# Layer of differential and windowed attention, gated convolution, merge, output projection

A Trainium2 kernel in raw Bass, and a series of changes to it. Each change is traced through the code, then its result is given.

The sync queue streams weight units through three `raw` slots; the scalar engine writes the high part of each unit, the vector engine the low part, and the tensor engine multiplies the parts in three products. Eight heads each produce three result tiles, stored to `y_dram` by the scalar queue, and sixteen merged blocks then combine three gates with three branch products. In the first merged block twelve `y` items join the weight ring and fill `y_hi` and `y_lo`; in the last one eight `m` items replace all but the last row of `act_hi` and `act_lo` for the output projection, and that row comes from `merged`. The scopes `c0`, `c1`, `c2` and `c3` start at the same base, so tensors of successive phases share bytes. Ring positions counted in `raw_in`, `hi_done` and `lo_done`, weight units counted in `pe_used`, and store counts in `y_stored` and `m_stored`, order the queues.

## The inputs

The reference program's inputs, by name, type and shape:

~~~text
x: float32 [1, 512, 2048]
norm_g: float32 [1, 2048]
w_in: float32 [1, 2048, 24576]
gate_b: float32 [1, 6144]
lambda_q1: float32 [1, 64]
lambda_k1: float32 [1, 64]
lambda_q2: float32 [1, 64]
lambda_k2: float32 [1, 64]
subln_g: float32 [1, 128]
conv_w: float32 [1, 3, 1024]
w_branch_a: float32 [1, 1024, 2048]
w_branch_b: float32 [1, 1024, 2048]
w_branch_c: float32 [1, 1024, 2048]
w_out: float32 [1, 2048, 2048]
final_g: float32 [2048]
~~~

## The kernel

This version passes the check below. Parts that the changes do not touch are left out, as marked.

~~~python
import math
from contextlib import ExitStack
import concourse.bass as bass
from concourse import mybir
P = 128
D = 2048
T = 512
KT = D // P
HEADS = 8
HU = 8 * P
RING = 3
NBLK1, NBLK2, NBLK3 = 18, 6, 16
NHU1, NHU2 = 36, 9
W1 = HEADS * NHU1
W2 = KT * NHU2
W3 = 2 * NBLK3
LAM_INIT = 0.8 - 0.6 * math.exp(-0.3 * 0)
EPS = 1e-6
FAR = 1e30
SCALE_A = 64 ** -0.5
SCALE_B = 128 ** -0.5
C_MA, C_M0, C_M12, C_ID, C_ONE, C_SL = 0, 512, 512 + 515, 1283, 1283 + 128, 1283 + 256
C_END = C_SL + 4 * HEADS
S_G, S_GB, S_SUB, S_CONV, S_FG = 0, 16, 64, 65, 89
S_END = 105
Y_ITEMS = [2, 2, 2, 2, 2, 1, 1, 0, 0]
M_ITEMS = [0, 0, 0, 0, 2, 2, 2, 2, 0]
N_Y, N_M = 12, 8
AQ, AK, AV, AZ, Q0, K0, Q1, K1, Q2, K2, V0, V1, V2, BZ, CB, CC, CX, CZ = range(NBLK1)
def first_merged_ring():
    ticks, y = [], 0
    for t in range(NHU2):
        items = [("y", y + m) for m in range(Y_ITEMS[t])]
        y += Y_ITEMS[t]
        ticks.append(items + [("w", W1 + RING + t)])
    return ticks
def last_merged_ring():
    ticks, m = [], 0
    for t in range(NHU2):
        ticks.append([("w", W1 + (KT - 1) * NHU2 + RING + t)] + [("m", m + x) for x in range(M_ITEMS[t])])
        m += M_ITEMS[t]
    return ticks
R_FIRST = W1 + RING
R_LAST = W1 + N_Y + (KT - 1) * NHU2 + RING
PLACE = {x: R_FIRST + n for n, x in enumerate(x for tick in first_merged_ring() for x in tick)}
PLACE |= {x: R_LAST + n for n, x in enumerate(x for tick in last_merged_ring() for x in tick)}
R_OUT = R_LAST + NHU2 + N_M
SPLIT = [AQ, AK, Q0, K0]
STAGED = SPLIT + [AV, V0, V1, V2]
TURN_P, TURN_V = [5, 8, 11, 14], [7, 10, 13]
TURN_SPLIT = [0, 1, 2, 3, 4, 5, 7, 8, 11, 14]
SPLIT_AT = (0, 8, 10)
FIRST_UNITS = [(0, 0), (1, 0), (0, 1), (1, 1)]
X_LOADS = [(0, 1), (1, 1)] + [(k, 2) for k in range(2, KT, 2)]
SQ_VECTOR, SQ_SCALAR = [9, 10], list(range(11, KT))
SQ_POOL = [k for k in range(KT) if k not in SQ_VECTOR + SQ_SCALAR]
X_ADDS = len(SQ_VECTOR + SQ_SCALAR)
BY_POOL = [3, 7, 11, 15]
BY_VECTOR = [k for k in range(KT) if k not in BY_POOL]
def program(nc, wst, x_t, cols_d, lam_d, const_d, out_d):
    f32, f32r = mybir.dt.float32, mybir.dt.float32r
    ALU, ACT, AX = mybir.AluOpType, mybir.ActivationFunctionType, mybir.AxisListType
    y_dram = nc.dram_tensor("y_dram", (3 * HEADS, P, T), f32, kind="Internal").ap()
    m_dram = nc.dram_tensor("m_dram", (KT, P, T), f32, kind="Internal").ap()
    with ExitStack() as ctx:
        def sb_in(c):
            return lambda name, shape, dt=f32: c.enter_context(nc.sbuf_tensor(name, shape, dt))
        def sem(name):
            return ctx.enter_context(nc.semaphore(name))
        sb = sb_in(ctx)
        act_hi, act_lo = sb("act_hi", [P, KT, T], f32r), sb("act_lo", [P, KT, T], f32r)
        raw = [sb(f"raw{i}", [P, HU]) for i in range(RING)]
        w_hi = [sb(f"w_hi{i}", [P, HU], f32r) for i in range(RING)]
        w_lo = [sb(f"w_lo{i}", [P, HU], f32r) for i in range(RING)]
        rstd = sb("rstd", [P, T])
        cols = sb("cols", [P, S_END])
        eps = sb("eps", [P, 1])
        lam_col = sb("lam_col", [P, 1])
        gsub = sb("gsub", [P, 1])
        ones = sb("ones", [P, P])
        ident = sb("ident", [P, P])
        with ExitStack() as c1:
            s1 = sb_in(c1)
            y_b, y_a = s1("y_b", [P, T]), s1("y_a", [P, T])
            y_c = y_b
            masks = s1("masks", [P, C_ID])
            slopes = s1("slopes", [P, 4 * HEADS])
            slope = s1("slope", [P, 4])
            taps = s1("taps", [P, 3])
            lam_in = s1("lam_in", [1, 4 * 64])
            lam_w = s1("lam_w", [1, 2 * 64])
            lam_s = s1("lam_s", [1, 8])
            nmax, sums, rsum = s1("nmax", [P, 2]), s1("sums", [P, 2]), s1("rsum", [P, 2])
            small_words = 2 * T + C_ID + 4 * HEADS + 7 + 6 * 64 + 8 + 6 + 64
            stage = [s1(f"stage{n}", [P, T]) for n in range(2)]
            z = s1("z", [P, T])
            cb, cc, cx = s1("cb", [P, T]), s1("cc", [P, T]), s1("cx", [P, T])
            blk = {b: stage[b % 2] for b in STAGED} | {AZ: z, BZ: z, CZ: z, CB: cb, CC: cc, CX: cx}
            for b in (Q1, K1, Q2, K2):
                blk[b] = s1(f"qk{b}", [P, T])
            qk_hi = {b: s1(f"qk_hi{b}", [P, T], f32r) for b in SPLIT}
            qk_lo = {b: s1(f"qk_lo{b}", [P, T], f32r) for b in SPLIT}
            v_hi, v_lo = s1("v_hi", [P, 4, P], f32r), s1("v_lo", [P, 4, P], f32r)
            v_g = {g: s1(f"v_g{g}", [P, 4, P]) for g in (1, 2)}
            pt_hi, pt_lo = s1("pt_hi", [P, 16 * P], f32r), s1("pt_lo", [P, 16 * P], f32r)
            pt_g = s1("pt_g", [P, 2, 4, P])
            sq_hi, sq_lo = s1("sq_hi", [P, T], f32r), s1("sq_lo", [P, T], f32r)
            ones_r = s1("ones_r", [P, P], f32r)
            th, tmp_a, o_a = s1("th", [P, T]), s1("tmp_a", [P, T]), s1("o_a", [P, T])
            sq_a, inv_a = th, tmp_a
            sc, pr = s1("sc", [P, 2 * T]), s1("pr", [P, 6 * P])
            u = s1("u", [P, T + 2])
            sc_a = sc[:, :].rearrange("p (m q) -> p m q", m=2)
            pt_a = [t[:, :].rearrange("p (n q) -> p n q", n=4) for t in (pt_hi, pt_lo)]
            pt_b = [t[:, :].rearrange("p (n c b) -> p n c b", n=4, c=4) for t in (pt_hi, pt_lo)]
        with ExitStack() as c0:
            s0 = sb_in(c0)
            s0("below", [P, small_words])
            x_raw = s0("x_raw", [P, KT, T])
            xacc, xacc_pool = s0("xacc", [P, T]), s0("xacc_pool", [P, T])
        with ExitStack() as c2:
            s2 = sb_in(c2)
            gate = [s2(f"gate{b}", [P, T]) for b in range(3)]
            merged = s2("merged", [P, T])
            y_hi, y_lo = s2("y_hi", [P, 3 * HEADS, T], f32r), s2("y_lo", [P, 3 * HEADS, T], f32r)
        with ExitStack() as c3:
            s3 = sb_in(c3)
            s3("kept", [P, 4 * T])
            res = s3("res", [P, KT, T])
            rsq = [s3(f"rsq{i}", [P, T]) for i in range(RING)]
            racc = s3("racc", [P, T])
            frstd = s3("frstd", [P, T])
            fcol = s3("fcol", [P, 4])
        pb = [ctx.enter_context(nc.psum_tensor(f"proj{i}", [P, T], f32)) for i in range(RING)]
        sc_ps = [ctx.enter_context(nc.psum_tensor(f"sc_ps{i}", [P, T], f32)) for i in range(2)]
        tr_ps = [ctx.enter_context(nc.psum_tensor(f"tr_ps{i}", [P, T], f32)) for i in range(2)]
        o_ps = ctx.enter_context(nc.psum_tensor("o_ps", [P, T], f32))
        cols_in, lam_ones_in, const_in = sem("cols_in"), sem("lam_ones_in"), sem("const_in")
        x_in = [sem(f"x_in{i}") for i in range(len(X_LOADS))]
        res_in = sem("res_in")
        raw_in = [sem(f"raw_in{i}") for i in range(RING)]
        y_stored = [sem(f"y_stored{b}") for b in range(3)]
        m_stored = sem("m_stored")
        out_stored = sem("out_stored")
        hi_done, lo_done, pe_used = sem("hi_done"), sem("lo_done"), sem("pe_used")
        evac_done = sem("evac_done")
        xh_done, xl_done = sem("xh_done"), sem("xl_done")
        xsq_done, xacc_add, ss_done, std_done = sem("xsq_done"), sem("xacc_add"), sem("ss_done"), sem("std_done")
        pool_sq, pool_add = sem("pool_sq"), sem("pool_add")
        sq_split = sem("sq_split")
        qh_done, ql_done, t_hi = sem("qh_done"), sem("ql_done"), sem("t_hi")
        m15_hi, m15_lo = sem("m15_hi"), sem("m15_lo")
        lam_sum, lam_exp, lam_set, lam_bc = sem("lam_sum"), sem("lam_exp"), sem("lam_set"), sem("lam_bc")
        s_ready, s_free = sem("s_ready"), sem("s_free")
        t_ready, t_free = sem("t_ready"), sem("t_free")
        o_ready, o_free = sem("o_ready"), sem("o_free")
        biased, exp_done, p_ready = sem("biased"), sem("exp_done"), sem("p_ready")
        th_ready, sq_ready, sd_ready, y_ready = sem("th_ready"), sem("sq_ready"), sem("sd_ready"), sem("y_ready")
        gate_done, m_ready = sem("gate_done"), sem("m_ready")
        rsq_done, racc_done, rg_done = sem("rsq_done"), sem("racc_done"), sem("rg_done")
        fcol_done, frstd_ps, frstd_done, fin_ready = sem("fcol_done"), sem("frstd_ps"), sem("frstd_done"), sem("fin_ready")
        fin_pool = sem("fin_pool")
        dve_step = sem("dve_step")
        block = ctx.enter_context(nc.Block())
        def natural(ap):
            return ap
        def by_class(ap):
            return ap.rearrange("p (b c) -> p c b", c=4)
        def as_class(ap):
            return ap.rearrange("p (c b) -> p c b", c=4)
        @block.sync
        def _(sp):
            def load_w(slot, n):
                src = wst[n, :, :] if isinstance(n, int) else wst[bass.ds(n, 1), :, :].rearrange("o p f -> p (o f)")
                sp.dma_start(raw[slot][:, :], src).then_inc(raw_in[slot], 16)
            def load_pair(slot, dram, item):
                sp.dma_start(raw[slot][:, :].rearrange("p (t q) -> p t q", t=2),
                             dram[2 * item:2 * item + 2, :, :].rearrange("t p q -> p t q")).then_inc(raw_in[slot], 16)
            sp.dma_start(cols[:, :], cols_d).then_inc(cols_in, 16)
            for g, (k, n) in enumerate(X_LOADS):
                if k in SPLIT_AT:
                    load_w(SPLIT_AT.index(k), SPLIT_AT.index(k))
                sp.dma_start(x_raw[:, k:k + n, :], x_t[k:k + n, :, :].rearrange("k p t -> p k t")).then_inc(x_in[g], 16)
            sp.dma_start(masks[:, :], const_d[:, 0:C_ID]).then_inc(const_in, 16)
            sp.dma_start(ident[:, :], const_d[:, C_ID:C_ID + P]).then_inc(const_in, 16)
            sp.dma_start(slopes[:, :], const_d[:, C_SL:C_END]).then_inc(const_in, 16)
            with sp.Fori(1, W1 // RING + 1) as i:
                for s in range(RING):
                    sp.wait_ge(lo_done, RING * i + s - RING + 1)
                    load_w(s, RING * i + s)
            for b in range(2):
                sp.wait_ge(y_stored[b], 16 * (HEADS + 1))
            r = W1 + RING
            for kind, n in [x for tick in first_merged_ring() for x in tick]:
                sp.wait_ge(lo_done, r - RING + 1)
                if kind == "y":
                    if n == N_Y - 1:
                        sp.wait_ge(y_stored[2], 16 * (HEADS + 1))
                    load_pair(r % RING, y_dram, n)
                else:
                    load_w(r % RING, n)
                r += 1
            n0 = W1 + NHU2 + RING
            with sp.Fori(0, (KT - 2) * NHU2 // RING) as i:
                for s in range(RING):
                    sp.wait_ge(lo_done, RING * i + (r + s - RING + 1))
                    load_w((r + s) % RING, RING * i + (n0 + s))
            r += (KT - 2) * NHU2
            for kind, n in [x for tick in last_merged_ring() for x in tick]:
                sp.wait_ge(lo_done, r - RING + 1)
                if kind == "m" and n < N_M - 1:
                    sp.wait_ge(m_stored, 16 * (2 * n + 3))
                    load_pair(r % RING, m_dram, n)
                elif kind == "m":
                    sp.wait_ge(m_stored, 16 * KT)
                    sp.dma_start(raw[r % RING][:, 0:T], m_dram[KT - 2, :, :]).then_inc(raw_in[r % RING], 16)
                else:
                    load_w(r % RING, n)
                r += 1
            n0 = W1 + W2 + RING
            left = W3 - RING
            with sp.Fori(0, left // RING) as i:
                for s in range(RING):
                    sp.wait_ge(lo_done, RING * i + (r + s - RING + 1))
                    load_w((r + s) % RING, RING * i + (n0 + s))
            for s in range(left - left % RING, left):
                sp.wait_ge(lo_done, r + s - RING + 1)
# ... lines 228 to 245 left out
            def add_squares(m, s):
                pool.wait_ge(rsq_done, 3 * m + (2 + s))
                pool.wait_ge(racc_done, 3 * m + (1 + s))
                nc.gpsimd.tensor_tensor(racc[:, :], racc[:, :], rsq[(1 + s) % RING][:, :], ALU.add).then_inc(racc_done, 1)
# ... lines 250 to 258 left out
        def _(pe):
            pe.sem_inc(pe_used, RING)
            def three(out, w_h, w_l, a_h, a_l, first, last):
                nc.tensor.matmul(out, w_h, a_h, start=first, stop=False)
                nc.tensor.matmul(out, w_h, a_l, start=False, stop=False)
                return nc.tensor.matmul(out, w_l, a_h, start=False, stop=last)
            def multiply(bank, slot, m_hi, m_lo, k0, first, last, fresh=False):
                for k in range(8):
                    if fresh:
                        pe.wait_ge(xl_done, k0 + k + 1)
                    ws = slice(k * P, (k + 1) * P)
                    end = three(pb[bank][:, :], w_hi[slot][:, ws], w_lo[slot][:, ws], m_hi[:, k0 + k, :],
                                m_lo[:, k0 + k, :], first and k == 0, last and k == 7)
                end.then_inc(pe_used, 1)
            def scaled(i, b):
                pe.wait_ge(evac_done, NBLK1 * i + (RING + b + 1))
            def split_ready(i, b):
                pe.wait_ge(ql_done, len(SPLIT) * i + (SPLIT.index(b) + 1))
# ... lines 277 to 286 left out
            def turn(i, idx, tiles):
                pe.wait_ge(t_free, 16 * i + (idx + 1))
                for n, tile in enumerate(tiles):
                    end = nc.tensor.transpose(tr_ps[idx % 2][:, n * P:(n + 1) * P], tile, ident[:, :])
                end.then_inc(t_ready, 1)
            def probs_a(i, q):
                pe.wait_ge(p_ready, 8 * i + (q + 1))
                turn(i, 1 + q, [pr[:, n * P:(n + 1) * P] for n in range(q + 1)])
            def values_a(i):
                pe.wait_ge(t_free, 16 * i + (2 + 5))
                pe.wait_ge(o_free, 2 * i + 1)
                for n in range(4):
                    end = three(o_ps[:, n * P:T], v_hi[:, n, :], v_lo[:, n, :], pt_a[0][:, n, n * P:T],
                                pt_a[1][:, n, n * P:T], n == 0, n == 3)
                end.then_inc(o_ready, 1)
            def squares_a(i):
                pe.wait_ge(sq_split, i + 1)
                pe.wait_ge(s_free, 9 * i + 5)
                nc.tensor.matmul(sc_ps[0][:, :], ones_r[:, :], sq_hi[:, :], start=True, stop=False)
                nc.tensor.matmul(sc_ps[0][:, :], ones_r[:, :], sq_lo[:, :], start=False, stop=True).then_inc(s_ready, 1)
# ... lines 307 to 317 left out
            def probs_b(i, c):
                pe.wait_ge(p_ready, 8 * i + (5 + c))
                turn(i, TURN_P[c], [pr[:, n * P:(n + 1) * P] for n in range(4)])
                turn(i, TURN_P[c] + 1, [pr[:, n * P:(n + 1) * P] for n in range(4, 6)])
# ... lines 322 to 333 left out
            def quarter(tile):
                return [tile[:, n * P:(n + 1) * P] for n in range(4)]
# ... lines 336 to 381 left out
            blocks(0, 2)
            with pe.Fori(1, HEADS) as i:
                blocks(i, 0)
            def merge_block(evac, ready, y_needed=(0, 0, 0)):
# ... lines 386 to 390 left out
                for b in range(3):
# ... lines 392 to 395 left out
                    multiply(b, (6 + b) % RING, y_hi, y_lo, 8 * b, True, True)
            evac0 = NBLK1 * HEADS
            merge_block(evac0, [W1 + t + 1 if t < RING else PLACE["w", W1 + t] + 1 for t in range(NHU2)],
                        [PLACE["y", 4 * b + 3] + 1 for b in range(3)])
            with pe.Fori(1, KT - 1) as j:
                merge_block(NBLK2 * j + evac0, [NHU2 * j + (W1 + N_Y + t + 1) for t in range(NHU2)])
            n_last = W1 + (KT - 1) * NHU2
            merge_block(NBLK2 * (KT - 1) + evac0,
                        [n_last + N_Y + t + 1 if t < RING else PLACE["w", n_last + t] + 1 for t in range(NHU2)])
            evac0 += NBLK2 * KT
            n0 = W1 + W2
            def out_block(bank, slot, evac, ready):
                pe.wait_ge(evac_done, evac + 1)
                for half in range(2):
                    for sem_, value in ready[half]:
                        pe.wait_ge(sem_, value)
                    multiply(bank, (slot + half) % RING, act_hi, act_lo, 8 * half, half == 0, half == 1)
            out_block(0, 0, evac0, [[(lo_done, PLACE["w", n0] + 1), (lo_done, PLACE["m", 3] + 1)],
                                    [(lo_done, PLACE["w", n0 + 1] + 1), (lo_done, PLACE["m", 7] + 1), (m15_lo, 1)]])
            def out_round(m):
                for s in range(3):
                    at = [R_OUT + 2 * s + half for half in range(2)]
                    ready = [[(lo_done, 6 * m + x)] for x in at]
                    out_block((1 + s) % RING, (2 + 2 * s) % RING, 3 * m + (evac0 + 1 + s), ready)
# ... lines 420 to 436 left out
        def _(act):
# ... lines 438 to 440 left out
            for b in range(3):
                act.sem_inc(y_stored[b], 16)
            act.sem_inc(m_stored, 16)
            def split_hi(slot_raw, slot_w, used, loads):
                act.wait_ge(raw_in[slot_raw], 16 * loads)
                act.wait_ge(pe_used, used)
                nc.scalar.activation(w_hi[slot_w][:, :], raw[slot_raw][:, :], ACT.Copy).then_inc(hi_done, 1)
            def split_hi_pair(slot_raw, dst, item, loads):
                act.wait_ge(raw_in[slot_raw], 16 * loads)
                nc.scalar.activation(dst[:, 2 * item:2 * item + 2, :].rearrange("p t q -> p (t q)"),
                                     raw[slot_raw][:, :], ACT.Copy).then_inc(hi_done, 1)
            def split_1(i, t):
                split_hi(t % RING, t % RING, NHU1 * i + (t + RING + 1), (NHU1 // RING) * i + (t // RING + 2))
            def square_x(k):
                act.wait_ge(xl_done, k + 1)
                nc.scalar.activation(x_raw[:, k, :], x_raw[:, k, :], ACT.Square).then_inc(xsq_done, 1)
# ... lines 457 to 469 left out
            def root_of_mean():
                act.wait_ge(ss_done, 1)
                nc.scalar.activation(rstd[:, :], o_ps[:, :], ACT.Sqrt, scale=1.0 / D, bias=eps[:, :]).then_inc(std_done, 1)
            def exps(i, idx, tile, spans, scale):
                act.wait_ge(biased, 8 * i + (idx + 1))
                for m, (lo, hi) in enumerate(spans):
                    end = nc.scalar.activation(tile[:, lo:hi], tile[:, lo:hi], ACT.Exp, scale=scale,
                                               bias=nmax[:, m:m + 1], accum_out=sums[:, m:m + 1])
                end.then_inc(exp_done, 1)
            def turned(i, idx, dst, n):
                assert idx in TURN_SPLIT
                act.wait_ge(t_ready, 16 * i + (idx + 1))
                nc.scalar.activation(dst, tr_ps[idx % 2][:, 0:n * P].rearrange("p (n q) -> p n q", n=n),
                                     ACT.Copy).then_inc(t_hi, 1)
            def split_block(i, w):
                act.wait_ge(evac_done, NBLK1 * i + (RING + w + 1))
                nc.scalar.activation(qk_hi[w][:, :], blk[w][:, :], ACT.Copy).then_inc(qh_done, 1)
            def tanh_half(i, w):
                act.wait_ge(evac_done, NBLK1 * i + (RING + w + 1))
                nc.scalar.activation(th[:, :], blk[w][:, :], ACT.Tanh, scale=0.5).then_inc(th_ready, 1)
            def store_y(i, b, tile):
                act.dma_start(y_dram[bass.ds(i + HEADS * b, 1), :, :].rearrange("o p q -> p (o q)"), tile[:, :]).then_inc(y_stored[b], 16)
            def head(i):
                fresh = isinstance(i, int)
                for w in range(NBLK1):
# ... lines 495 to 528 left out
                    if w == 9:
                        act.wait_ge(y_ready, 2 * i + 1)
                        store_y(i, 0, y_a)
                    if w == 15:
                        act.wait_ge(o_free, 2 * i + 3)
                        store_y(i, 1, y_b)
                    if w == CZ:
                        act.wait_ge(y_ready, 2 * i + 2)
                        store_y(i, 2, y_c)
            head(0)
            with act.Fori(1, HEADS) as i:
                head(i)
            def tanh_gate(done, b, col):
                act.wait_ge(evac_done, done)
                nc.scalar.activation(gate[b][:, :], gate[b][:, :], ACT.Tanh, scale=0.5, bias=col).then_inc(gate_done, 1)
            evac0 = NBLK1 * HEADS + RING
            r = W1 + RING
            for t, tick in enumerate(first_merged_ring()):
# ... lines 547 to 587 left out
            def split_3(m, t):
                a, b = r + 2 + t, n + 2 + t
                split_hi(a % RING, b % RING, 6 * m + (b + 1), 2 * m + (a // RING + 1))
            def square_out(evac, k, s, rounds):
# ... lines 592 to 601 left out
                nc.scalar.activation(x_k, x_k, ACT.Copy, scale=g_k).then_inc(rg_done, 1)
            evac1 = NBLK1 * HEADS + NBLK2 * KT + RING
            for t in range(2):
                a, b = r + t, n + t
                split_hi(a % RING, b % RING, b + 1, a // RING + 1)
            square_out(evac1 + 1, 0, 0, None)
            def out_round(m, splits):
                for s in range(3):
                    for half in range(2):
                        if 2 * s + half < splits:
                            split_3(m, 2 * s + half)
                    k = 3 * m + (1 + s)
                    square_out(3 * m + (evac1 + 2 + s), k, (1 + s) % RING,
                               None if isinstance(m, int) and k < RING else 3 * m + (s - 1))
# ... lines 616 to 627 left out
        def _(dve):
            steps = {"base": 0, "n": 0, "i": 0, "per": 0}
            def link(ins):
                steps["n"] += 1
                ins.then_inc(dve_step, 1)
                done = steps["base"] + steps["n"]
                dve.wait_ge(dve_step, steps["per"] * steps["i"] + done if steps["per"] else done)
            def enter(i, per):
                steps.update(i=i, per=per, base=steps["base"] + steps["n"], n=0)
            def leave(count):
                assert steps["n"] == steps["per"], steps
                steps.update(base=steps["base"] + steps["per"] * count, n=0, i=0, per=0)
# ... lines 640 to 645 left out
            def split_lo(slot_raw, slot_w, hi):
                dve.wait_ge(hi_done, hi)
                tt(w_lo[slot_w][:, :], raw[slot_raw][:, :], w_hi[slot_w][:, :].bitcast(f32), ALU.subtract).then_inc(lo_done, 1)
            def split_lo_pair(slot_raw, lo, hi_part, item, hi):
                dve.wait_ge(hi_done, hi)
                tt(lo[:, 2 * item:2 * item + 2, :].rearrange("p t q -> p (t q)"), raw[slot_raw][:, :],
                   hi_part[:, 2 * item:2 * item + 2, :].rearrange("p t q -> p (t q)").bitcast(f32), ALU.subtract).then_inc(lo_done, 1)
            def split_1(i, t):
                split_lo(t % RING, t % RING, NHU1 * i + (t + RING + 1))
            def x_low(k):
                dve.wait_ge(xh_done, k + 1)
                stt(act_lo[:, k, :], x_raw[:, k, :], cols[:, S_G + k:S_G + k + 1], act_hi[:, k, :].bitcast(f32),
                    ALU.mult, ALU.subtract).then_inc(xl_done, 1)
# ... lines 659 to 691 left out
            def reciprocal_root():
                dve.wait_ge(std_done, 1)
                nc.vector.memset(u[:, 0:2], 0.0)
                nc.vector.tensor_copy(ones_r[:, :], ones[:, :])
                link(nc.vector.reciprocal(rstd[:, :], rstd[:, :]))
                dve.wait_ge(lam_bc, 1)
                nc.vector.tensor_copy(lam_col[:, :], tr_ps[0][:, 0:1])
# ... lines 699 to 718 left out
            def norm_a(i, q):
                n = P * (q + 1)
                dve.wait_ge(exp_done, 8 * i + (q + 1))
                link(nc.vector.reciprocal(rsum[:, :], sums[:, :]))
                link(tt(rsum[:, 1:2], rsum[:, 1:2], lam_col[:, :], ALU.mult))
                link(ts(tmp_a[:, 0:n], sc_a[:, 1, 0:n], rsum[:, 1:2], None, ALU.mult))
                stt(pr[:, 0:n], sc_a[:, 0, 0:n], rsum[:, 0:1], tmp_a[:, 0:n], ALU.mult, ALU.subtract).then_inc(p_ready, 1)
# ... lines 726 to 738 left out
            def norm_b(i, c):
                dve.wait_ge(exp_done, 8 * i + (5 + c))
                link(nc.vector.reciprocal(rsum[:, 0:1], sums[:, 0:1]))
                ts(pr[:, :], sc[:, 0:6 * P], rsum[:, 0:1], None, ALU.mult).then_inc(p_ready, 1)
            def turned(i, idx, hi_part, dst, n):
                dve.wait_ge(t_hi, len(TURN_SPLIT) * i + (TURN_SPLIT.index(idx) + 1))
                tt(dst, tr_ps[idx % 2][:, 0:n * P].rearrange("p (n q) -> p n q", n=n), hi_part.bitcast(f32),
                   ALU.subtract).then_inc(t_free, 1)
            def turned_whole(i, idx, dst, n):
                dve.wait_ge(t_ready, 16 * i + (idx + 1))
                nc.vector.tensor_copy(dst, tr_ps[idx % 2][:, 0:n * P].rearrange("p (n q) -> p n q", n=n)).then_inc(t_free, 1)
            def split_block(i, w):
                dve.wait_ge(qh_done, len(SPLIT) * i + (SPLIT.index(w) + 1))
                tt(qk_lo[w][:, :], blk[w][:, :], qk_hi[w][:, :].bitcast(f32), ALU.subtract).then_inc(ql_done, 1)
            def silu(i, idx, w):
                dve.wait_ge(th_ready, 3 * i + (idx + 1))
                link(stt(blk[w][:, :], th[:, :], 1.0, blk[w][:, :], ALU.add, ALU.mult))
            def head(i):
                fresh = isinstance(i, int)
                link(nc.vector.tensor_copy(slope[:, :], slopes[:, bass.ds(4 * i, 4)]))
                link(nc.vector.tensor_copy(taps[:, :], cols[:, bass.ds(3 * i + S_CONV, 3)]))
                for w in range(NBLK1):
                    if 3 <= w < 7:
                        norm_a(i, w - 3)
                    if 11 <= w < 15:
                        norm_b(i, w - 11)
                    if not (fresh and w < 2):
                        split_1(i, 2 * w)
                    if fresh and w == 0:
                        split_1(i, 1)
                        split_1(i, 2)
                        reciprocal_root()
                    if w == 4:
                        silu(i, 0, AZ)
                    if w == 12:
                        turned(i, TURN_V[0], v_hi[:, :, :], v_lo[:, :, :], 4)
                    if w in (13, 14):
                        turned_whole(i, TURN_V[w - 12], v_g[w - 12][:, :, :], 4)
                    if w == 14:
                        silu(i, 1, BZ)
                    if w == 9:
                        dve.wait_ge(sd_ready, i + 1)
                        link(nc.vector.reciprocal(inv_a[:, :], inv_a[:, :]))
                        link(stt(o_a[:, :], o_a[:, :], gsub[:, :], inv_a[:, :], ALU.mult, ALU.mult))
                        dve.wait_ge(y_stored[0], 16 * i + 16)
                        stt(y_a[:, :], o_a[:, :], 0.5, blk[AZ][:, :], ALU.mult, ALU.mult).then_inc(y_ready, 1)
                    scale_block(i, w)
                    if not (fresh and w == 0):
                        split_1(i, 2 * w + 1)
                    if w in SPLIT:
                        split_block(i, w)
                    if 2 <= w < 6:
                        bias_a(i, w - 2)
                    if 10 <= w < 14:
                        bias_b(i, w - 10)
                    if w == 3:
                        turned(i, 0, v_hi[:, :, :], v_lo[:, :, :], 4)
                    if 3 <= w < 7:
                        q = w - 3
                        turned(i, 1 + q, *[t[:, 0:q + 1, q * P:(q + 1) * P] for t in pt_a], q + 1)
                    if 11 <= w < 15:
                        c = w - 11
                        turned(i, TURN_P[c], *[t[:, :, c, :] for t in pt_b], 4)
                        turned_whole(i, TURN_P[c] + 1, pt_g[:, :, c, :], 2)
                    if w == 7:
                        dve.wait_ge(o_ready, 2 * i + 1)
                        nc.vector.tensor_copy(o_a[:, :], o_ps[:, :]).then_inc(o_free, 1)
                        dve.wait_ge(sq_ready, i + 1)
                        tt(sq_lo[:, :], sq_a[:, :], sq_hi[:, :].bitcast(f32), ALU.subtract).then_inc(sq_split, 1)
                    if w == 8:
                        dve.wait_ge(s_ready, 9 * i + 5)
                        ts(sq_a[:, :], sc_ps[0][:, :], 1.0 / P, EPS, ALU.mult, ALU.add).then_inc(s_free, 1)
                    if w == 15:
                        dve.wait_ge(o_ready, 2 * i + 2)
                        dve.wait_ge(y_stored[1], 16 * i + 16)
                        dve.wait_ge(y_stored[2], 16 * i + 16)
                        stt(y_b[:, :].rearrange("p (b c) -> p b c", c=4), o_ps[:, :].rearrange("p (c b) -> p b c", c=4), 0.5,
                            blk[BZ][:, :].rearrange("p (b c) -> p b c", c=4), ALU.mult, ALU.mult).then_inc(o_free, 1)
                    if w == CX:
                        dve.wait_ge(evac_done, NBLK1 * i + (RING + CX + 1))
                        link(tt(u[:, 2:T + 2], blk[CC][:, :], blk[CX][:, :], ALU.mult))
                        link(ts(blk[CC][:, :], u[:, 2:T + 2], taps[:, 2:3], None, ALU.mult))
                        link(stt(blk[CC][:, :], u[:, 1:T + 1], taps[:, 1:2], blk[CC][:, :], ALU.mult, ALU.add))
                        link(stt(blk[CC][:, :], u[:, 0:T], taps[:, 0:1], blk[CC][:, :], ALU.mult, ALU.add))
                        link(tt(blk[CC][:, :], blk[CC][:, :], blk[CB][:, :], ALU.mult))
                    if w == CZ:
                        silu(i, 2, CZ)
                        dve.wait_ge(y_stored[2], 16 * i + 16)
                        dve.wait_ge(y_stored[1], 16 * i + 32)
                        stt(y_c[:, :], blk[CC][:, :], 0.5, blk[CZ][:, :], ALU.mult, ALU.mult).then_inc(y_ready, 1)
            dve.wait_ge(const_in, 16 * 3)
            before = steps["n"]
            head(0)
            links = steps["n"] - before - 1
            with dve.Fori(1, HEADS) as i:
                enter(i - 1, links)
                head(i)
                leave(HEADS - 1)
            def merge(j, t, used, gates):
                if t in (1, 3, 5):
                    b = t // 2
                    dve.wait_ge(pe_used, used)
                    tt(gate[b][:, :], pb[b][:, :], rstd[:, :], ALU.mult).then_inc(evac_done, 1)
                if t >= 6:
                    b = t - 6
                    dve.wait_ge(pe_used, used)
                    dve.wait_ge(gate_done, gates)
                    stt(gate[b][:, :], gate[b][:, :], 1.0, pb[b][:, :], ALU.add, ALU.mult).then_inc(evac_done, 1)
                    if b == 1:
                        dve.wait_ge(evac_done, NBLK2 * j + (NBLK1 * HEADS + RING + 5))
                        link(tt(gate[0][:, :], gate[0][:, :], gate[1][:, :], ALU.add))
                    if b == 2:
                        dve.wait_ge(evac_done, NBLK2 * j + (NBLK1 * HEADS + RING + 6))
                        dve.wait_ge(m_stored, 16 * j + 16)
                        tt(merged[:, :], gate[0][:, :], gate[2][:, :], ALU.add).then_inc(m_ready, 1)
            n_last = W1 + (KT - 1) * NHU2
            r = W1 + RING
            for t, tick in enumerate(first_merged_ring()):
                for kind, n in tick:
                    if kind == "y":
                        split_lo_pair(r % RING, y_lo, y_hi, n, r + 1)
                    else:
                        split_lo(r % RING, n % RING, r + 1)
                    r += 1
                if t == 1:
                    for b in range(3):
                        dve.wait_ge(y_stored[b], 16 * (HEADS + 1))
                merge(0, t, W1 + RING + t + 1, 3)
            with dve.Fori(1, KT - 1) as j:
                enter(j - 1, 1)
                for t in range(NHU2):
                    split_lo(t % RING, t % RING, NHU2 * j + (W1 + N_Y + RING + t + 1))
                    merge(j, t, NHU2 * j + (W1 + RING + t + 1), 3 * j + 3)
                leave(KT - 2)
            r = R_LAST
            for t, tick in enumerate(last_merged_ring()):
                if t >= 6:
                    merge(KT - 1, t, n_last + RING + t + 1, 3 * KT)
                for kind, n in tick:
                    if kind == "w":
                        split_lo(r % RING, n % RING, r + 1)
                    elif n < N_M - 1:
                        split_lo_pair(r % RING, act_lo, act_hi, n, r + 1)
                    else:
                        dve.wait_ge(hi_done, r + 1)
                        tt(act_lo[:, KT - 2, :], raw[r % RING][:, 0:T], act_hi[:, KT - 2, :].bitcast(f32),
                           ALU.subtract).then_inc(lo_done, 1)
                    r += 1
                if t < 6:
                    merge(KT - 1, t, n_last + RING + t + 1, 3 * KT)
            dve.wait_ge(m15_hi, 1)
            tt(act_lo[:, KT - 1, :], merged[:, :], act_hi[:, KT - 1, :].bitcast(f32), ALU.subtract).then_inc(m15_lo, 1)
            r, n = R_OUT, W1 + W2 + RING
            def add_residual(used, bank, blk_i):
                dve.wait_ge(pe_used, used)
                x_i = res[:, blk_i, :] if isinstance(blk_i, int) else res[:, bass.ds(blk_i, 1), :].rearrange("p o q -> p (o q)")
                stt(x_i, pb[bank][:, :], 0.5, x_i, ALU.mult, ALU.add).then_inc(evac_done, 1)
            for t in range(2):
                split_lo((r + t) % RING, (n + t) % RING, r + t + 1)
            dve.wait_ge(res_in, 16)
            add_residual(n + 2, 0, 0)
            def out_round(m, splits):
                for s in range(3):
                    for half in range(2):
                        t = 2 * s + half
                        if t < splits:
                            split_lo((r + 2 + t) % RING, (n + 2 + t) % RING, 6 * m + (r + 2 + t + 1))
                    add_residual(6 * m + (n + 2 + 2 * s + 2), (1 + s) % RING, 3 * m + (1 + s))
            with dve.Fori(0, 4) as m:
                out_round(m, 6)
            out_round(4, 3)
            dve.wait_ge(std_done, 2)
            nc.vector.reciprocal(fcol[:, :], fcol[:, :]).then_inc(fcol_done, 1)
            dve.wait_ge(frstd_done, 1)
            for k in BY_VECTOR:
                tt(res[:, k, :], res[:, k, :], frstd[:, :], ALU.mult).then_inc(fin_ready, 1)
def kernel(**inputs):
    import numpy as np
    import concourse.bacc as bacc
    from concourse.bass_utils import run_bass_kernel_spmd
    def get(name):
        return np.ascontiguousarray(inputs[name])
    const = np.zeros((P, C_END), np.float32)
    p = np.arange(P)[:, None]
    dist = p + (T - P) - np.arange(T)[None, :]
    const[:, C_MA:C_MA + T] = np.where(dist >= 0, dist, FAR)
    dist = 4 * p + 3 - np.arange(515)[None, :]
    const[:, C_M0:C_M0 + 515] = np.where((dist >= 0) & (dist <= 128), dist, FAR)
    dist = 4 * (p - np.arange(P)[None, :])
    const[:, C_M12:C_M12 + P] = np.where(dist >= 0, dist, FAR)
    const[:, C_M12 + P:C_M12 + 2 * P] = np.where((dist >= 0) & (dist % 16 == 0), dist, FAR)
    const[:, C_ID:C_ID + P] = np.eye(P)
    const[:, C_ONE:C_ONE + P] = 1.0
    slopes = 2.0 ** (-8.0 * np.arange(1, 4 * HEADS + 1) / (4 * HEADS))
    for h in range(HEADS):
        const[:, C_SL + 4 * h] = -slopes[h] / SCALE_A
        for g in range(3):
            const[:, C_SL + 4 * h + 1 + g] = -slopes[HEADS + g * HEADS + h] / SCALE_B
    def units(w, half):
        return w[half * 8 * P:(half + 1) * 8 * P].reshape(8, P, -1, P).transpose(2, 1, 0, 3).reshape(-1, P, HU)
    w_in = get("w_in")[0]
    wi = [units(w_in, half) for half in range(2)]
    wb = [units(get(f"w_branch_{x}")[0], 0) for x in "abc"]
    wo = [units(get("w_out")[0], half) for half in range(2)]
    nb = HEADS
    order = [0, nb, 2 * nb, 3 * nb]
    b0 = 4 * nb
    order += [b0, b0 + nb, b0 + 3 * nb, b0 + 4 * nb, b0 + 6 * nb, b0 + 7 * nb]
    order += [b0 + 2 * nb, b0 + 5 * nb, b0 + 8 * nb, b0 + 9 * nb]
    c0 = b0 + 10 * nb
    order += [c0, c0 + nb, c0 + 2 * nb, c0 + 3 * nb]
    g0 = c0 + 4 * nb
    wst = np.empty((W1 + W2 + W3, P, HU), np.float32)
    n = 0
    for h in range(HEADS):
        for b in order:
            for half in range(2):
                wst[n] = wi[half][b + h]
                n += 1
    for n_first, (w, half) in enumerate(FIRST_UNITS):
        wst[n_first] = wi[half][order[w]]
    for j in range(KT):
        for b in range(3):
            for half in range(2):
                wst[n] = wi[half][g0 + b * KT + j]
                n += 1
        for b in range(3):
            wst[n] = wb[b][j]
            n += 1
    for j in range(NBLK3):
        for half in range(2):
            wst[n] = wo[half][j]
            n += 1
    x_t = np.ascontiguousarray(get("x")[0].T).reshape(KT, P, T)
    cols = np.concatenate([
        get("norm_g")[0].reshape(KT, P).T,
        get("gate_b")[0].reshape(3, KT, P).transpose(2, 1, 0).reshape(P, 48),
        get("subln_g")[0].reshape(P, 1),
        get("conv_w")[0].reshape(3, HEADS, P).transpose(2, 1, 0).reshape(P, 24),
        get("final_g").reshape(KT, P).T], axis=1)
    lam = np.stack([get(f"lambda_{x}")[0] for x in ("q1", "k1", "q2", "k2")]).reshape(1, 256)
    arrays = {"wst": wst, "x_t": x_t, "cols_d": np.ascontiguousarray(cols), "lam_d": lam, "const_d": const}
    nc = bacc.Bacc("TRN2", target_bir_lowering=False, num_devices=1)
    args = [nc.dram_tensor(k, a.shape, mybir.dt.from_np(a.dtype), kind="ExternalInput").ap() for k, a in arrays.items()]
    args.append(nc.dram_tensor("out_0", (KT, P, T), mybir.dt.float32, kind="ExternalOutput").ap())
    program(nc, *args)
    r = run_bass_kernel_spmd(nc, [arrays], core_ids=[0])
    return r.results[0]["out_0"].reshape(D, T).T.reshape(1, T, D)
~~~

## The check

Each version is built for the chip and then run in the instruction-level simulator with its race detector on. The run must end, and the outputs must be finite and agree with the reference within bounds. A version can fail by a data race (a PSUM bank conflict among them), a semaphore race, a deadlock, NaN or inf, wrong values, a read of memory that it has not written, or a refusal by the build. The simulator fills memory that was never written with NaN and refuses most reads of bytes that still belong to an earlier tile.

## Change 1, to the kernel above

~~~diff
--- before.py
+++ after.py
@@ -23,8 +23,8 @@
 C_END = C_SL + 4 * HEADS
 S_G, S_GB, S_SUB, S_CONV, S_FG = 0, 16, 64, 65, 89
 S_END = 105
-Y_ITEMS = [2, 2, 2, 2, 2, 1, 1, 0, 0]
-M_ITEMS = [0, 0, 0, 0, 2, 2, 2, 2, 0]
+Y_ITEMS = [1, 2, 2, 2, 2, 2, 1, 0, 0]
+M_ITEMS = [0, 0, 0, 0, 2, 2, 2, 1, 1]
 N_Y, N_M = 12, 8
 AQ, AK, AV, AZ, Q0, K0, Q1, K1, Q2, K2, V0, V1, V2, BZ, CB, CC, CX, CZ = range(NBLK1)
 def first_merged_ring():
@@ -81,8 +81,6 @@
         ident = sb("ident", [P, P])
         with ExitStack() as c1:
             s1 = sb_in(c1)
-            y_b, y_a = s1("y_b", [P, T]), s1("y_a", [P, T])
-            y_c = y_b
             masks = s1("masks", [P, C_ID])
             slopes = s1("slopes", [P, 4 * HEADS])
             slope = s1("slope", [P, 4])
@@ -91,7 +89,9 @@
             lam_w = s1("lam_w", [1, 2 * 64])
             lam_s = s1("lam_s", [1, 8])
             nmax, sums, rsum = s1("nmax", [P, 2]), s1("sums", [P, 2]), s1("rsum", [P, 2])
-            small_words = 2 * T + C_ID + 4 * HEADS + 7 + 6 * 64 + 8 + 6 + 64
+            small_words = C_ID + 4 * HEADS + 7 + 6 * 64 + 8 + 6 + 64
+            y_b, y_a = s1("y_b", [P, T]), s1("y_a", [P, T])
+            y_c = y_b
             stage = [s1(f"stage{n}", [P, T]) for n in range(2)]
             z = s1("z", [P, T])
             cb, cc, cx = s1("cb", [P, T]), s1("cc", [P, T]), s1("cx", [P, T])
~~~

The change moves `y_b` and `y_a` behind the small tensors, takes `2 * T` off `small_words`, and redistributes the entries of `Y_ITEMS` and `M_ITEMS`. Two things are to be checked: whether the last stores out of `y_b` and `y_a` have ended before any `c2` tensor overwrites their bytes, and whether `x_raw` shares bytes only with tensors first written after its last read.

The tensors from `masks` to `rsum` add up to 1720 words, so without padding `y_b` covers words 1720 to 2232. `c2` starts at the same base: `gate` and `merged` fill 2048 words and `y_hi` follows. The tail of `y_b` lies on `y_hi[:, 0, :]`.

The last reader of `y_b` is `store_y(i, 2, y_c)` of head 7, which the scalar queue issues at `if w == CZ:`. Item 0 follows on that queue, and `split_hi_pair` waits on `raw_in` only. The load behind it waits for 144 on `y_stored[0]` and `y_stored[1]`; `y_stored[2]` is awaited on the sync queue only at item 11. The vector engine's tick-1 wait holds back `gate`, not this scalar write. An issued store is not a finished one, so item 0 takes the bytes while the store still has to read `y_b`.

`x_raw` now starts at word 1784, over `y_b` and `y_a`. Their first writes, at `w == 15` and `w == 9` of head 0, follow `reciprocal_root` and its `std_done`, so that place holds. The store reads `y_b` bytes that already belong to `y_hi`.

Verdict: it reads memory that it has not written, or goes out of bounds.

Result: the version read memory that it had not written, or went out of bounds.

~~~text
RuntimeError: Attempt to read data for sbuf tensor y_b (id: 34) accessed memory that's potentially conflicting with
  - y_hi (line 67, 
~~~

## Change 2, to the kernel above

~~~diff
--- before.py
+++ after.py
@@ -23,7 +23,7 @@
 C_END = C_SL + 4 * HEADS
 S_G, S_GB, S_SUB, S_CONV, S_FG = 0, 16, 64, 65, 89
 S_END = 105
-Y_ITEMS = [2, 2, 2, 2, 2, 1, 1, 0, 0]
+Y_ITEMS = [2, 2, 2, 1, 2, 1, 1, 1, 0]
 M_ITEMS = [0, 0, 0, 0, 2, 2, 2, 2, 0]
 N_Y, N_M = 12, 8
 AQ, AK, AV, AZ, Q0, K0, Q1, K1, Q2, K2, V0, V1, V2, BZ, CB, CC, CX, CZ = range(NBLK1)
@@ -81,8 +81,6 @@
         ident = sb("ident", [P, P])
         with ExitStack() as c1:
             s1 = sb_in(c1)
-            y_b, y_a = s1("y_b", [P, T]), s1("y_a", [P, T])
-            y_c = y_b
             masks = s1("masks", [P, C_ID])
             slopes = s1("slopes", [P, 4 * HEADS])
             slope = s1("slope", [P, 4])
@@ -91,7 +89,7 @@
             lam_w = s1("lam_w", [1, 2 * 64])
             lam_s = s1("lam_s", [1, 8])
             nmax, sums, rsum = s1("nmax", [P, 2]), s1("sums", [P, 2]), s1("rsum", [P, 2])
-            small_words = 2 * T + C_ID + 4 * HEADS + 7 + 6 * 64 + 8 + 6 + 64
+            small_words = C_ID + 4 * HEADS + 7 + 6 * 64 + 8 + 6 + 64
             stage = [s1(f"stage{n}", [P, T]) for n in range(2)]
             z = s1("z", [P, T])
             cb, cc, cx = s1("cb", [P, T]), s1("cc", [P, T]), s1("cx", [P, T])
@@ -109,6 +107,8 @@
             th, tmp_a, o_a = s1("th", [P, T]), s1("tmp_a", [P, T]), s1("o_a", [P, T])
             sq_a, inv_a = th, tmp_a
             sc, pr = s1("sc", [P, 2 * T]), s1("pr", [P, 6 * P])
+            y_a, y_b = s1("y_a", [P, T]), s1("y_b", [P, T])
+            y_c = y_b
             u = s1("u", [P, T + 2])
             sc_a = sc[:, :].rearrange("p (m q) -> p m q", m=2)
             pt_a = [t[:, :].rearrange("p (n q) -> p n q", n=4) for t in (pt_hi, pt_lo)]
@@ -852,6 +852,8 @@
                         dve.wait_ge(m_stored, 16 * j + 16)
                         tt(merged[:, :], gate[0][:, :], gate[2][:, :], ALU.add).then_inc(m_ready, 1)
             n_last = W1 + (KT - 1) * NHU2
+            for b in range(3):
+                dve.wait_ge(y_stored[b], 16 * (HEADS + 1))
             r = W1 + RING
             for t, tick in enumerate(first_merged_ring()):
                 for kind, n in tick:
@@ -860,9 +862,6 @@
                     else:
                         split_lo(r % RING, n % RING, r + 1)
                     r += 1
-                if t == 1:
-                    for b in range(3):
-                        dve.wait_ge(y_stored[b], 16 * (HEADS + 1))
                 merge(0, t, W1 + RING + t + 1, 3)
             with dve.Fori(1, KT - 1) as j:
                 enter(j - 1, 1)
@@ -872,8 +871,6 @@
                 leave(KT - 2)
             r = R_LAST
             for t, tick in enumerate(last_merged_ring()):
-                if t >= 6:
-                    merge(KT - 1, t, n_last + RING + t + 1, 3 * KT)
                 for kind, n in tick:
                     if kind == "w":
                         split_lo(r % RING, n % RING, r + 1)
@@ -884,8 +881,7 @@
                         tt(act_lo[:, KT - 2, :], raw[r % RING][:, 0:T], act_hi[:, KT - 2, :].bitcast(f32),
                            ALU.subtract).then_inc(lo_done, 1)
                     r += 1
-                if t < 6:
-                    merge(KT - 1, t, n_last + RING + t + 1, 3 * KT)
+                merge(KT - 1, t, n_last + RING + t + 1, 3 * KT)
             dve.wait_ge(m15_hi, 1)
             tt(act_lo[:, KT - 1, :], merged[:, :], act_hi[:, KT - 1, :].bitcast(f32), ALU.subtract).then_inc(m15_lo, 1)
             r, n = R_OUT, W1 + W2 + RING
~~~

The change moves `y_a` and `y_b` behind `pr`, shrinks `small_words`, redistributes `Y_ITEMS`, takes the vector engine's `y_stored` waits before the first merged block, and runs each last-block `merge` after its tick's splits. Two things are to be checked: whether the stores from `y_a` and `y_b` end before `c2` tensors overwrite them, and whether no last-block split waits on the `merge` now behind it.

The `c1` tensors ahead of `y_a` add up to 22584 words, so without padding `y_a` and `y_b` cover 22584 to 23608. In `c2`, `y_lo` starts at word 14336, which puts them under its slots 16 to 18, items 8 and 9. The vector engine alone writes `y_lo`, and its queue first waits for 144 on all three `y_stored`: 16 at the start plus 16 for each of eight heads. The `y_ready` and `o_free` counts that release those stores come from head 7, ahead of the wait. The stores are over before the overwrite.

In the last block the tick-6 weight takes the slot of unit `n_last + 6`, so its split follows that multiply into `pb[0]`, which `merge` emptied at tick 1. Ticks 7 and 8 stand on `pb[1]` and `pb[2]`, emptied at ticks 3 and 5. The `m` loads need `m_stored` up to 256, from blocks 0 to 14. No split needs the `merge` behind it. In the first block, item 11 in tick 7 precedes the tick-8 weight, which takes the slot used by branch 2.

Verdict: it passes the check.

Result: the version passed the check.

## Change 3, on top of change 2

~~~diff
--- before.py
+++ after.py
@@ -23,8 +23,8 @@
 C_END = C_SL + 4 * HEADS
 S_G, S_GB, S_SUB, S_CONV, S_FG = 0, 16, 64, 65, 89
 S_END = 105
-Y_ITEMS = [2, 2, 2, 1, 2, 1, 1, 1, 0]
-M_ITEMS = [0, 0, 0, 0, 2, 2, 2, 2, 0]
+Y_ITEMS = [1, 2, 2, 2, 2, 2, 1, 0, 0]
+M_ITEMS = [0, 0, 0, 0, 2, 2, 1, 2, 1]
 N_Y, N_M = 12, 8
 AQ, AK, AV, AZ, Q0, K0, Q1, K1, Q2, K2, V0, V1, V2, BZ, CB, CC, CX, CZ = range(NBLK1)
 def first_merged_ring():
@@ -81,6 +81,8 @@
         ident = sb("ident", [P, P])
         with ExitStack() as c1:
             s1 = sb_in(c1)
+            y_b, y_a = s1("y_b", [P, T]), s1("y_a", [P, T])
+            y_c = y_b
             masks = s1("masks", [P, C_ID])
             slopes = s1("slopes", [P, 4 * HEADS])
             slope = s1("slope", [P, 4])
@@ -89,7 +91,7 @@
             lam_w = s1("lam_w", [1, 2 * 64])
             lam_s = s1("lam_s", [1, 8])
             nmax, sums, rsum = s1("nmax", [P, 2]), s1("sums", [P, 2]), s1("rsum", [P, 2])
-            small_words = C_ID + 4 * HEADS + 7 + 6 * 64 + 8 + 6 + 64
+            small_words = 2 * T + C_ID + 4 * HEADS + 7 + 6 * 64 + 8 + 6 + 64
             stage = [s1(f"stage{n}", [P, T]) for n in range(2)]
             z = s1("z", [P, T])
             cb, cc, cx = s1("cb", [P, T]), s1("cc", [P, T]), s1("cx", [P, T])
@@ -107,8 +109,6 @@
             th, tmp_a, o_a = s1("th", [P, T]), s1("tmp_a", [P, T]), s1("o_a", [P, T])
             sq_a, inv_a = th, tmp_a
             sc, pr = s1("sc", [P, 2 * T]), s1("pr", [P, 6 * P])
-            y_a, y_b = s1("y_a", [P, T]), s1("y_b", [P, T])
-            y_c = y_b
             u = s1("u", [P, T + 2])
             sc_a = sc[:, :].rearrange("p (m q) -> p m q", m=2)
             pt_a = [t[:, :].rearrange("p (n q) -> p n q", n=4) for t in (pt_hi, pt_lo)]
@@ -862,6 +862,9 @@
                     else:
                         split_lo(r % RING, n % RING, r + 1)
                     r += 1
+                if t == 1:
+                    for b in range(3):
+                        dve.wait_ge(y_stored[b], 16 * (HEADS + 1))
                 merge(0, t, W1 + RING + t + 1, 3)
             with dve.Fori(1, KT - 1) as j:
                 enter(j - 1, 1)
~~~

The change returns `y_b` and `y_a` to the start of `c1`, restores `2 * T` in `small_words`, redistributes `Y_ITEMS` and `M_ITEMS`, and repeats the `y_stored` waits at tick 1. Two things are to be checked: whether the stores from `y_b` and `y_a` end before `gate` overwrites them, and whether each `m` item enters `act_hi` and `act_lo` only after the matmuls reading the old values.

`y_b` covers words 0 to 512 and `y_a` 512 to 1024, the bytes of `gate[0]` and `gate[1]`; `y_hi` begins at word 2048 and touches neither. The first writes to these gates are `merge(0, 1, ...)` and `merge(0, 3, ...)` on the vector queue. That queue waits for 144 on each `y_stored` before the first ring item: 16 at the start and 16 for each of eight stores. Semaphores only rise here, so the repeated wait at tick 1 passes at once. The stores have ended before either gate is written.

Units 423 to 428 are the gate halves of the last block. Rows 0 to 7 of `act_hi` and `act_lo` are last read by unit 427, rows 8 to 15 by unit 428. Within a tick the weight comes first: the tick-4 weight takes the slot of unit 427 and the tick-5 weight that of unit 428, and `split_hi` waits on `pe_used`. Items 0 to 3 lie in ticks 4 and 5, items 4 to 7 in ticks 6, 7, 7 and 8. Every `m` item follows its last reader, and each low part follows `hi_done`. The `y` items all lie in ticks 0 to 6, ahead of the tick-6 weight and of `merge(0, 6, ...)`, the first waits for a branch multiply.

Verdict: it passes the check.

Result: the version passed the check.

## Change 4, to the kernel above

~~~diff
--- before.py
+++ after.py
@@ -23,7 +23,7 @@
 C_END = C_SL + 4 * HEADS
 S_G, S_GB, S_SUB, S_CONV, S_FG = 0, 16, 64, 65, 89
 S_END = 105
-Y_ITEMS = [2, 2, 2, 2, 2, 1, 1, 0, 0]
+Y_ITEMS = [1, 2, 2, 2, 2, 1, 2, 0, 0]
 M_ITEMS = [0, 0, 0, 0, 2, 2, 2, 2, 0]
 N_Y, N_M = 12, 8
 AQ, AK, AV, AZ, Q0, K0, Q1, K1, Q2, K2, V0, V1, V2, BZ, CB, CC, CX, CZ = range(NBLK1)
~~~

The change redistributes the twelve `y` items over the ticks of the first merged block by editing `Y_ITEMS`. Two things are to be checked: whether items 3, 7 and 11 can be split without waiting on the branch multiplies that need them, and whether the queues agree on every ring position, so that `raw_in`, `hi_done` and `lo_done` count the same items.

The new entries sum to twelve. Ring positions start at 291, and items 3, 7 and 11 land at 296, 302 and 308. Within a tick the `y` items precede the weight. The tick-6 weight at 309 takes the slot of unit `W1 + 6`, the first branch unit, so it is the first ring entry that stands behind a branch multiply. The vector engine's `merge(0, 6, ...)`, which waits for that multiply on `pe_used`, follows the splits of its tick. All twelve items are therefore split with no branch multiply ahead of them, and no circle forms.

The sync, scalar and vector queues all walk `first_merged_ring()`, and `PLACE` is built from the same list, so the tensor engine's `PLACE["y", 4 * b + 3] + 1` becomes 297, 303 and 309. A position is loaded once, split high once and split low once; it raises `hi_done` and `lo_done` by one each and `raw_in[r % RING]` by 16. The block still holds 12 + 9 = 21 positions, a multiple of `RING`, so the following loop starts at 312 with the same slots and counts.

Verdict: it passes the check.

Result: the version passed the check.

## Change 5, to the kernel above

~~~diff
--- before.py
+++ after.py
@@ -23,8 +23,8 @@
 C_END = C_SL + 4 * HEADS
 S_G, S_GB, S_SUB, S_CONV, S_FG = 0, 16, 64, 65, 89
 S_END = 105
-Y_ITEMS = [2, 2, 2, 2, 2, 1, 1, 0, 0]
-M_ITEMS = [0, 0, 0, 0, 2, 2, 2, 2, 0]
+Y_ITEMS = [1, 2, 2, 2, 2, 2, 1, 0, 0]
+M_ITEMS = [0, 0, 0, 0, 2, 2, 2, 1, 1]
 N_Y, N_M = 12, 8
 AQ, AK, AV, AZ, Q0, K0, Q1, K1, Q2, K2, V0, V1, V2, BZ, CB, CC, CX, CZ = range(NBLK1)
 def first_merged_ring():
~~~

The change redistributes the entries of `Y_ITEMS` and `M_ITEMS`, with one `y` item in the first tick and the last `m` item in tick 8. Two things are to be checked: whether the `y` items of each branch are split before its multiply without a circular wait, and whether each `m` item overwrites `act_hi` and `act_lo` only after the last matmul reading their old values.

Items 3, 7 and 11 sit in ticks 2, 4 and 6, at ring positions 296, 302 and 308. The tick-6 weight at 309 takes the slot of unit `W1 + 6` and is the first entry behind a branch multiply; `merge(0, 6, ...)` follows its tick's splits. The tensor engine's `y_needed` values come from `PLACE`, as 297, 303 and 309. Every item is split before any queue waits for a branch, so there is no circle.

In the last block, units 423 to 428 are the gate halves; rows 0 to 7 of `act_hi` and `act_lo` are last read by unit 427, rows 8 to 15 by unit 428. The tick-4 weight takes the slot of unit 427 and the tick-5 weight that of unit 428, each ahead of its tick's `m` items, and `split_hi` waits on `pe_used`. Items 0 to 3 are in ticks 4 and 5, items 4 and 5 in tick 6, item 6 in tick 7 and item 7 in tick 8. Each follows the last reader of its rows. Item 7 waits for `m_stored` at 256, which blocks 0 to 14 supply, and `out_block` waits for `PLACE["m", 7] + 1`, which moves with it.

Verdict: it passes the check.

Result: the version passed the check.

## Change 6, on top of change 5

~~~diff
--- before.py
+++ after.py
@@ -24,7 +24,7 @@
 S_G, S_GB, S_SUB, S_CONV, S_FG = 0, 16, 64, 65, 89
 S_END = 105
 Y_ITEMS = [1, 2, 2, 2, 2, 2, 1, 0, 0]
-M_ITEMS = [0, 0, 0, 0, 2, 2, 2, 1, 1]
+M_ITEMS = [0, 0, 0, 0, 2, 2, 1, 2, 1]
 N_Y, N_M = 12, 8
 AQ, AK, AV, AZ, Q0, K0, Q1, K1, Q2, K2, V0, V1, V2, BZ, CB, CC, CX, CZ = range(NBLK1)
 def first_merged_ring():
@@ -852,6 +852,8 @@
                         dve.wait_ge(m_stored, 16 * j + 16)
                         tt(merged[:, :], gate[0][:, :], gate[2][:, :], ALU.add).then_inc(m_ready, 1)
             n_last = W1 + (KT - 1) * NHU2
+            for b in range(3):
+                dve.wait_ge(y_stored[b], 16 * (HEADS + 1))
             r = W1 + RING
             for t, tick in enumerate(first_merged_ring()):
                 for kind, n in tick:
~~~

The change moves one `m` item from tick 6 to tick 7 and adds vector-engine waits on all three `y_stored` semaphores before the first merged block. Two things are to be checked: whether every store those waits count can finish without later vector work, and whether the `m` items keep `PLACE`, `m_stored` and the reuse of `act_hi` and `act_lo` in step.

Each `y_stored` starts at 16 and gains 16 per head, so the new waits ask for eight finished stores. For head 7 the scalar queue issues them after `y_ready` reaches 15, `o_free` reaches 17 and `y_ready` reaches 16. Those increments sit on the vector engine's `stt` lines at `w == 9`, `w == 15` and `CZ`, all inside `head(i)`, ahead of the wait. The last weight split of that head, unit 290, takes the slot of unit 287, whose low part was made at `w == 16`. Nothing left for the stores comes from later vector work, so the wait ends.

Item 5 now follows the tick-7 weight. The three queues and `PLACE` all use `last_merged_ring()`: the tick-7 weight is at position 450, item 5 at 451, item 6 at 452 and item 7 at 454, seventeen positions as before. Item 5 waits for `m_stored` at 208, 16 plus twelve blocks, which covers blocks 10 and 11. It writes rows 10 and 11, last read by unit 428; the tick-5 weight takes that unit's slot, so item 5 is behind it on `pe_used`.

Verdict: it passes the check.

Result: the version passed the check.

## Change 7, on top of change 3

~~~diff
--- before.py
+++ after.py
@@ -91,7 +91,7 @@
             lam_w = s1("lam_w", [1, 2 * 64])
             lam_s = s1("lam_s", [1, 8])
             nmax, sums, rsum = s1("nmax", [P, 2]), s1("sums", [P, 2]), s1("rsum", [P, 2])
-            small_words = 2 * T + C_ID + 4 * HEADS + 7 + 6 * 64 + 8 + 6 + 64
+            small_words = C_ID + 4 * HEADS + 7 + 6 * 64 + 8 + 6 + 64
             stage = [s1(f"stage{n}", [P, T]) for n in range(2)]
             z = s1("z", [P, T])
             cb, cc, cx = s1("cb", [P, T]), s1("cc", [P, T]), s1("cx", [P, T])
@@ -862,9 +862,6 @@
                     else:
                         split_lo(r % RING, n % RING, r + 1)
                     r += 1
-                if t == 1:
-                    for b in range(3):
-                        dve.wait_ge(y_stored[b], 16 * (HEADS + 1))
                 merge(0, t, W1 + RING + t + 1, 3)
             with dve.Fori(1, KT - 1) as j:
                 enter(j - 1, 1)
@@ -874,6 +871,8 @@
                 leave(KT - 2)
             r = R_LAST
             for t, tick in enumerate(last_merged_ring()):
+                if t >= 6:
+                    merge(KT - 1, t, n_last + RING + t + 1, 3 * KT)
                 for kind, n in tick:
                     if kind == "w":
                         split_lo(r % RING, n % RING, r + 1)
~~~

The change takes `2 * T` off `small_words`, removes the tick-1 `y_stored` waits, and adds a `merge` call before the splits in ticks 6 to 8 of the last block. Two things are to be checked: whether `small_words` still keeps `x_raw` clear of `masks` and the other tensors loaded early, and whether each `gate[b]` is finished and counted in `evac_done` exactly once.

`y_b` and `y_a` take words 0 to 1024 of `c1`, so without padding the tensors from `masks` to `rsum` run from 1024 to 2744, with `lam_in` at 2346 to 2602. `c0` starts at the same base, and `small_words` is now 1784. `x_raw` begins there, and its block `k = 1` covers words 2296 to 2808, all of `lam_in`. The sync queue loads that block with no wait before it, while `lam_in` is filled from `lam_d` by a separate load, on lines left out. The Trainium skill's page "DMA: Bandwidth & Descriptors" orders two transfers by a completion semaphore only. Both loads write the bytes of `lam_in`, and no wait puts the `x_raw` load after the other.

Other faults come later. The `masks` load reaches word 2307, over `x_raw`, but is issued after all nine `x` loads. In the last block, ticks 6 to 8 call `merge` twice, so `gate[b]` is multiplied twice and `evac_done` gains nine instead of six. The removed tick-1 waits repeat those ahead of the block. The unordered writes of `x_raw` and `lam_in` come first, in the opening loads.

Verdict: it fails with a data race.

Result: the version failed with a data race.

~~~text
RaceCondition: Single-core race (core 0)
WRITE(x_raw) without proper synchronization with prior op WRITE(lam_in) that updates lam_ones_in to 16, but this WRITE only waited on lam_ones_in >= 0. Both are SDMA packets (numbered per (queue, engine) ring, over the whole run, in the order their producers registered them): prior is packets on HWDGE queue of Activation (qActDynamicHW) engines 0 (#0 on engine 0); current is packets on HWDGE queue of SP (qSPDynamicHW) engines 0,1,2,3,4,5,6,7,8,9,10,11,12,13,14,15 (#3 on engine 0): different DMA queues, and nothing but a waited semaphore orders packets across queues. Remedy: wait the earlier DM [cut]
[cut]
~~~
